# A change to a kernel

A Trainium2 kernel in Tile. Each change is traced through the code before it is run; then its result is given, and at the end why.

## The inputs

From the reference program:

~~~python
D_MODEL = 1024
BATCH = 1
SEQ = 512
DEPTH = 1
GRID_W = 64
CTX_LEN = 256
MIX_W = D_MODEL
NA_HEADS = 8
NA_HEAD_DIM = 64
NA_W = NA_HEADS * NA_HEAD_DIM
NA_KH = 8
NA_KW = 16
SGU_GROUPS = 8
SGU_W = MIX_W - NA_W
SGU_GROUP_DIM = SGU_W // SGU_GROUPS
SGU_CHUNK = 128
IN_COLS = 3 * NA_W + 2 * SGU_W
N_GROUPS = 4
EXPERTS_PER_GROUP = 4
N_EXPERTS = N_GROUPS * EXPERTS_PER_GROUP
TOP_K = 2
D_EXPERT = D_MODEL // 2
N_MOD = 6
EPS = 1e-6
DEPTH_2 = 2
D_MIX = D_MODEL
D_CONV = D_MIX // 4
D_LRU = D_MIX // 4
D_ATTN = D_MIX // 2
CONV_KERNEL = 31
LRU_HEADS = 4
LRU_HEAD_DIM = D_LRU // LRU_HEADS
LRU_CONV = 4
LRU_C = 8.0
HEAD_DIM = 64
N_Q_HEADS = D_ATTN // HEAD_DIM
N_KV_HEADS = 2
GQA_REP = N_Q_HEADS // N_KV_HEADS
KV_DIM = N_KV_HEADS * HEAD_DIM
WINDOW = 128
BLOCK = 128
REL_BUCKETS = 32
REL_MAX_DIST = 128
D_FF = 2816
ALPHA = (2.0 * DEPTH_2) ** 0.25
BETA = (8.0 * DEPTH_2) ** -0.25
LN_EPS = 1e-5
D_IN = 2 * D_CONV + 2 * D_LRU + D_ATTN + 2 * KV_DIM
def setup_inputs(seed=0):
    out = dict(first_inputs(seed))
    for name, value in second_inputs(seed + 1).items():
        if name != "x":
            out[name + "_2"] = value
    return out
def setup_inputs(seed=0):
    import zlib
    import numpy as np
    out = dict(_drawn_inputs(seed))
    spreads = {}
    factors = {'q_gain': 8.0,
     'k_gain': 8.0,
     'rpb': 8.0,
     'sgu_ln': 200.0,
     'sgu_b': 200.0,
     'out_gain': 16.587,
     'rg_b': 200.0,
     're_b': 200.0,
     'conv_dw_b_2': 8.0,
     'conv_ln_g_2': 3.138,
     'conv_ln_b_2': 8.0,
     'lru_conv_b_2': 3.857,
     'lru_ba_2': 64.0,
     'lru_bx_2': 31.638,
     'attn_sinks_2': 23.436,
     'rg_w': 2.889,
     're_w': 3.533,
     'w1': 2.746,
     'rel_bias_2': 2.782}
    for name, (base, spread) in spreads.items():
        noise = np.random.default_rng([zlib.crc32(name.encode()), seed]).standard_normal(out[name].shape)
        drawn = base * np.exp(spread * noise) if base else spread * noise
        out[name] = __import__('jax').numpy.asarray(drawn.astype(out[name].dtype))
    for name, factor in factors.items():
        out[name] = (out[name] * factor).astype(out[name].dtype)
    return out
~~~

## The kernel

This version passes the check below. Parts that the changes do not touch are left out, as marked.

~~~python
from contextlib import ExitStack, contextmanager
import numpy as np
import concourse.bass as bass
from concourse import mybir
F32 = mybir.dt.float32
F32R = mybir.dt.float32r
I32 = mybir.dt.int32
AF = mybir.ActivationFunctionType
OP = mybir.AluOpType
AX = mybir.AxisListType
P = 128
D = 1024
S = 512
KD = D // P
ND = 512
# ... lines 16 to 25 left out
HALVES = (slice(0, 256), slice(256, 512))
SETS = {"natural_log_exp_and_others": (AF.Exp, AF.Ln),
        "gelu_apprx_tanh_and_others": (AF.Gelu_apprx_tanh, AF.Tanh), "silu_and_others": (AF.Silu, AF.Tanh)}
AHEAD = 210
WAIT = mybir.DependencyInfo(mybir.DependencyClass.Sync, mybir.DependencyReason.DATA)
# ... lines 31 to 37 stand in the diff
C_J = 668
C_DUM = 676
C_BASE = 678
C_SEG = 696
C_W = 776
# ... lines 43 to 47 left out
class Weights(list):
# ... lines 49 to 52 left out
class Pieces:
    def __init__(self, c, src):
        self.c, self.src = c, src
# ... lines 56 to 59 left out
class Core:
    def __init__(self, tc, stack, a):
        self.tc, self.nc, self.a = tc, tc.nc, a
        pool = lambda name, bufs, **k: stack.enter_context(tc.tile_pool(name=name, bufs=bufs, reuse_waits="tile", **k))
        self.cst = pool("cst", 1)
        self.keep = pool("keep", 1)
        self.rawp = pool("raw", 2)
        self.spl = pool("spl", 4)
        self.tmp = pool("tmp", 9)
        self.xs = pool("xs", 4)
        self.psum = None
        self.dram = pool("dram", 1, space=bass.MemoryType.DRAM)
        nc = self.nc
        self.cs = self.cst.tile([P, KD, 2], F32, name="cs")
        nc.scalar.dma_start(self.cs, a["cc"])
        self.k = self.cst.tile([P, C_W], F32, name="consts")
        nc.scalar.dma_start(self.k, a["consts"])
        self.ident = self.k[:, C_ID:C_ID + P]
        self.ones = self.k[:, C_ONE:C_ONE + P]
        self.eps6 = self.cst.tile([P, 1], F32, name="eps6")
        nc.vector.memset(self.eps6, 1e-6)
        self.eps5 = self.cst.tile([P, 1], F32, name="eps5")
        nc.vector.memset(self.eps5, 1e-5)
        self.vecs = self.cst.tile([P, a["vecs"].shape[1]], F32, name="vecs")
        nc.scalar.dma_start(self.vecs, a["vecs"])
        self.v2 = self.cst.tile([P, V_W], F32, name="vecs2")
        nc.scalar.dma_start(self.v2, a["vecs2"])
        self.tiny = self.cst.tile([P, 1], F32, name="tiny")
        nc.vector.memset(self.tiny, 1e-18)
        self.few, self.loads = 0, []
        self.more_raws()
        self.ahead = AHEAD
        self.forget_table()
    @contextmanager
    def banks(self, **tags):
        with self.tc.tile_pool(name="psum", bufs=1, space=bass.MemoryType.PSUM, reuse_waits="tile") as pool:
# ... lines 96 to 98 left out
    def ps(self, name):
        pool, tags = self.psum
        tag = name if name in tags else "any"
        return pool.tile([P, 512], F32, name=name, tag=tag, bufs=tags[tag])
    def t(self, name="t", dtype=F32, shape=(P, 512)):
        return self.tmp.tile(list(shape), dtype, name=name, tag="t")
# ... lines 105 to 115 left out
            r = pool.tile([P, 2048], F32, name="raw", tag=tag)
# ... lines 117 to 127 left out
    def chunk(self, src, n=2048, room=None):
        with self.tc.high_priority(offset=self.ahead):
            r = self.load(src, n) if src.space == bass.MemoryType.DRAM else src
            w = Weights()
            for o in range(0, n, PIECE):
                m = min(PIECE, n - o)
                if room is None:
                    h = self.spl.tile([P, PIECE], F32R, name="wh", tag="wh")
                    l = self.spl.tile([P, PIECE], F32R, name="wl", tag="wl")
                else:
                    h, l = room(o)
                self.split(h[:, :m], l[:, :m], r[:, o:o + m])
                w.append((h, l))
        return w
    def first_chunks(self, src, early):
        w = Weights()
        def step(j):
            h = self.spl.tile([P, PIECE], F32R, name="wh", tag="wh")
            l = self.spl.tile([P, PIECE], F32R, name="wl", tag="wl")
            self.split(h, l, r[j // 2][:, j % 2 * PIECE:(j % 2 + 1) * PIECE])
            w.append((h, l))
        with self.tc.high_priority(offset=self.ahead):
            r = [self.load(src[j], 2048) for j in range(2)]
            for j in range(early):
                step(j)
        return w, [lambda j=j: step(j) for j in range(early, 4)]
    def split(self, h, l, x):
        self.nc.scalar.copy(h, x)
        self.nc.vector.tensor_sub(l, x, h.bitcast(F32))
    def mm3(self, ps, ah, al, bh, bl, first, last):
        mm = self.nc.tensor.matmul
        if bl is None:
            mm(ps, al.bitcast(F32), bh, start=first, stop=False)
            mm(ps, ah.bitcast(F32), bh, start=False, stop=last)
            return
        mm(ps, al, bh, start=first, stop=False)
        mm(ps, ah, bl, start=False, stop=False)
        mm(ps, ah, bh, start=False, stop=last)
    def rstd(self, out, ssq, n, eps):
        nc = self.nc
        w = out.free_size()
        if w > 64:
            y, q = self.t("rs0")[:, :w], self.t("rs1")[:, :w]
        else:
            small = self.cst.tile([P, 2, w], F32, name="rss", tag="rss%d" % w, bufs=2)
            y, q = small[:, 0], small[:, 1]
        self.act(y, ssq, AF.Ln, bias=self.eps6 if eps == 1e-6 else self.eps5, scale=1.0 / n)
        self.act(y, y, AF.Exp, scale=-0.5)
        nc.vector.tensor_mul(q, y, y)
        nc.vector.scalar_tensor_tensor(q, ssq, n * eps, q, op0=OP.add, op1=OP.mult)
        nc.vector.tensor_scalar(q, q, -0.5 / n, 1.5, op0=OP.mult, op1=OP.add)
        nc.vector.tensor_mul(out, y, q)
# ... lines 180 to 186 left out
    def act(self, out, x, func, **more):
# ... lines 188 to 190 left out
        self.users.append(i)
    def queue(self, later, earlier):
        if earlier is not None:
            self.tc.add_manual_dep(later.ins, earlier.ins.name, QUEUED)
    def forget_table(self):
        self.tab, self.loaded, self.users = None, None, []
    def new_xs(self, name):
# ... lines 198 to 227 stand in the diff
    for k in range(KD):
        sq = c.t("sq")
        nc.scalar.square(sq[:, :n], x[:, k])
        nc.tensor.matmul(ps[:, :n], c.ones, sq[:, :n], start=k == 0, stop=k == KD - 1)
    rs = c.t("rs")
    c.rstd(rs[:, :n], ps[:, :n], D, 1e-6)
    for k in range(KD):
        nc.vector.tensor_mul(x[:, k], x[:, k], rs[:, :n])
def modulate(c, x, n, cols, cond, hi, lo):
    nc = c.nc
    for k in range(KD):
        sc, sh = cols[:, 0, k, cond:cond + 1], cols[:, 1, k, cond:cond + 1]
        h = c.t("h")[:, :n]
        nc.scalar.activation(hi(k), x[:, k], AF.Identity, bias=sh, scale=sc)
        nc.vector.tensor_scalar(h, x[:, k], sc, sh, op0=OP.mult, op1=OP.add)
        nc.vector.tensor_sub(lo(k), h, hi(k).bitcast(F32))
def head_norm(c, ps, ms, n, gain):
    rs = c.t("hrs")
    c.rstd(rs[:, :n], ms[:, :n], 64, 1e-6)
# ... lines 247 to 253 stand in the diff
        phase.enter_context(c.banks(any=8))
        cs = c.cs
        with tc.high_priority():
            for half in range(2):
                xload = nc.sync.dma_start(x[:, half * 4:half * 4 + 4], a["xT"][:, half * 4:half * 4 + 4])
        c.act(cs, cs, AF.Silu)
        nc.vector.memset(cst, 0.0)
        nc.vector.tensor_copy(cst[:, :, 0:2], cs)
        cols = c.cst.tile([P, 2, KD, 2], F32, name="cols")
        pc = c.ps("cols")
        hh, hl = c.new_xs("hh"), c.new_xs("hl")
        rms_in(c, x, S)
        with tc.tile_pool(name="early", bufs=6, reuse_waits="tile") as early, tc.issue_after(xload.ins):
            c.more_raws((early, "raw", 6), own_first=True)
# ... lines 268 to 275 stand in the diff
            ready = nc.vector.tensor_scalar_add(cols[:, 0], cols[:, 0], 1.0)
            xc = c.rawp.tile([P, KD, CTX], F32, name="xc", tag="raw")
            nc.sync.dma_start(xc, a["ctxT"])
            c.more_raws()
        R = st.enter_context(tc.tile_pool(name="attn", bufs=1, reuse_waits="tile"))
        R2 = st.enter_context(tc.tile_pool(name="attn2", bufs=4, reuse_waits="tile"))
        R3 = st.enter_context(tc.tile_pool(name="attn3", bufs=3, reuse_waits="tile"))
# ... lines 283 to 291 left out
        qh = [RQ.tile([P, 4, P], F32R, name="qh", tag="q") for _ in range(4)]
        ql = [RQ.tile([P, 4, P], F32R, name="ql", tag="q") for _ in range(4)]
        late = []
        def heads(w, xh, xl, n, gain, done):
            ps = [c.ps("ph") for _ in range(2)]
            for k in range(KD):
# ... lines 298 to 300 left out
            sq = [c.t("hsq") for _ in range(2)]
            for mm in range(2):
                nc.scalar.square(sq[mm][:, :n], ps[mm][:, :n])
            late.append((ps, sq, n, gain, done))
        def finish():
            if late:
                ps, sq, n, gain, done = late.pop()
                ms = [c.ps("hms") for _ in range(2)]
                for mm in range(2):
                    nc.tensor.matmul(ms[mm][:, :n], c.k[:, C_BLK:C_BLK + P], sq[mm][:, :n], start=True, stop=True)
                for mm in range(2):
                    done(mm, head_norm(c, ps[mm], ms[mm], n, gain)[:, :n])
        def put_q(m, v):
            c.split(qh[m].rearrange("p t (r c) -> p t r c", r=8), ql[m].rearrange("p t (r c) -> p t r c", r=8),
                    v.rearrange("p (r t c) -> p t r c", r=8, t=4))
        hch = R3.tile([P, KD, CTX], F32R, name="hch", tag="b8")
        hcl = R3.tile([P, KD, CTX], F32R, name="hcl", tag="b8")
        for half in range(2):
            w = c.chunk(a["w_q"][half])
            heads(w, lambda k: at(hh, k), lambda k: at(hl, k), S, qg, lambda mm, v, half=half: put_q(2 * half + mm, v))
            if half == 0:
# ... lines 322 to 324 left out
        for half in range(2):
            w = c.chunk(a["w_k"][half])
            heads(w, lambda k: at(hh, k), lambda k: at(hl, k), S, kg,
                  lambda mm, v, half=half: c.split(kh[:, 2 * half + mm], kl[:, 2 * half + mm], v))
            heads(w, lambda k: hch[:, k], lambda k: hcl[:, k], CTX, kg,
                  lambda mm, v, half=half: c.split(kch[:, 2 * half + mm], kcl[:, 2 * half + mm], v))
        def tokens(w, sh, sl):
            ps = c.ps("tok")
            for k in range(KD):
# ... lines 334 to 337 left out
        w = [c.chunk(a["w_v"][half]) for half in range(2)]
        for i in range(4):
            v = c.t("v")
            nc.scalar.copy(v, own(w, i))
            finish()
            nc.gpsimd.dma_start(v_dram[i * P:(i + 1) * P, :], v)
        vc = R.tile([P, 2, ND], F32, name="vc")
        for i in range(2):
            nc.scalar.copy(vc[:, i], tokens(w, lambda k: hch[:, k, i * P:(i + 1) * P], lambda k: hcl[:, k, i * P:(i + 1) * P]))
        vw = c.keep.tile([P, 4, 2, ND], F32, name="vw", tag="x")
        grid = v_dram.rearrange("(r c) n -> r c n", c=64)
# ... lines 349 to 351 left out
        gate = R3.tile([P, 4, ND], F32, name="gate", tag="b8")
        vn = R3.tile([P, 4, ND], F32, name="vn", tag="b8")
        mv = R.tile([P, 4, 2], F32, name="mv")
        og = c.vecs[:, 2:10]
        held = {}
        def weights(name):
            held["w"] = [c.chunk(a[name][half]) for half in range(2)]
        def vs_tile(i):
            if i == 0:
                weights("w_vs")
            c.act(vn[:, i], own(held["w"], i), AF.Gelu_apprx_tanh)
            bs = c.t("bs")
            nc.vector.bn_stats(bs[:, 0:6], vn[:, i])
            nc.vector.bn_aggr(mv[:, i], bs[:, 0:6])
        def u_tile(i):
            if i == 0:
                weights("w_u")
            c.act(gate[:, i], own(held["w"], i), AF.Gelu_apprx_tanh)
        def sgu_norm():
            lnb = c.t("lnb")
            nc.gpsimd.dma_start(lnb, a["sgu_ln"].partition_broadcast(P))
            c.rstd(mv[:, :, 1], mv[:, :, 1], 1, 1e-6)
# ... lines 374 to 404 stand in the diff
            sc = [c.ps("sc") for _ in range(2)]
            for part in range(2):
                for step in range(3):
                    for e in range(2):
                        pr = slice(e * 64, e * 64 + 64)
                        q = (ql, qh, qh)[step][m][pr, t]
                        if part == 0:
# ... lines 412 to 418 stand in the diff
                s = sc[e].rearrange("p (a k) -> p a k", a=2)
                nc.vector.tensor_tensor_reduce(out=s, in0=s, in1=held[m][e][:, var:4:3 - var], scale=1.0, scalar=-3e38,
                                               op0=OP.add, op1=OP.max, accum_out=s8[:, 0, e:e + 1])
            nc.vector.tensor_scalar_mul(s8[:, 1], s8[:, 0], -1.0)
            prob = []
            for e in range(2):
                prob.append(ring[(m * 8 + t * 2 + e) // 4 % 2][:, (m * 8 + t * 2 + e) % 4])
# ... lines 426 to 455 stand in the diff
                b = R2.tile([P, 4, 256], F32, name="bias", tag="bias")
                nc.gpsimd.dma_start(b[:, 0:3], a["rpb"][2 * m + e])
                nc.gpsimd.memset(b[:, 3], 0.0)
                held[m].append(b)
        for i in range(4):
            vs_tile(i)
        with tc.issue_after(ready.ins):
# ... lines 463 to 470 stand in the diff
            ring = [c.xs.tile([P, 4, 512], F32, name="ring", tag="xs") for _ in range(2)]
            ready = [(s, scores(*s)) for s in steps[:2]]
# ... lines 473 to 497 stand in the diff
            c.split(at(yh, m), at(yl, m), y)
        phase.close()
    return yh, yl
def moe_route(c, lg, R, between):
    nc = c.nc
    T = lambda name, *shape, dtype=F32: R.tile([P] + list(shape), dtype, name=name, tag=name)
    X = AX.X
    k4 = lambda o, *shape: c.k[:, o:o + shape[-1]].unsqueeze(1).to_broadcast([P] + list(shape))
    last = lambda ap, n: ap.unsqueeze(len(ap.shape)).to_broadcast(list(ap.shape) + [n])
# ... lines 507 to 520 left out
    for j, oh in enumerate((oh1, oh2)):
# ... lines 522 to 524 left out
    nc.scalar.copy(tri1[:, 0:P], c.k[:, C_TRI:C_TRI + P])
    nc.scalar.copy(tri1[:, P:2 * P], c.ones)
    both = tri1[:, 2 * P:2 * P + 5 * NE]
    nc.vector.tensor_scalar(both[:, 64:], c.ones[:, 0:NE], 0.0, None, op0=OP.mult)
    between(nc.vector.tensor_add(both[:, 0:64], A2[:, 0], A2[:, 1]))
    ps = c.ps("rank")
# ... lines 531 to 533 left out
    def chosen(v, name):
# ... lines 535 to 538 left out
        else:
            nc.vector.tensor_mul(p.rearrange("p (j i) e -> p j i e", j=2), a.rearrange("p (j i) e -> p j i e", j=2),
                                 v.unsqueeze(1).to_broadcast([P, 2, 4, NE]))
        nc.vector.tensor_reduce(o, p, axis=X, op=OP.add)
        return o
    eid = chosen(c.k[:, C_EID:C_EID + NE].unsqueeze(1), "eid")
# ... lines 545 to 571 left out
    nc.vector.scalar_tensor_tensor(rw, eid, float(P), rk, op0=OP.mult, op1=OP.add)
# ... lines 573 to 586 left out
    pt = c.ps("table")
# ... lines 588 to 611 left out
    first = T("first", FIXED, dtype=I32)
# ... lines 613 to 630 left out
    def rows(v, name):
# ... lines 632 to 635 left out
FIXED = 3
PRE = 13
class Expert:
    def __init__(self, c, R, rows, w, src, g_f, hf_dram, x_dram):
        self.c, self.R, self.rows, self.w, self.g_f, self.x_dram, self.src = c, R, rows, w, g_f, x_dram, src
        self.g = R.tile([P, D], F32, name="hg", tag="d4", bufs=10)
        c.nc.gpsimd.indirect_dma_start(out=self.g, out_offset=None, in_=hf_dram,
                                       in_offset=bass.IndirectOffsetOnAxis(ap=rows, axis=0))
# ... lines 644 to 646 left out
    def turn(self):
# ... lines 648 to 650 left out
        for half in range(2):
            ps = c.ps("gT")
            for q in range(4):
                k = half * 4 + q
                nc.tensor.transpose(ps[:, q * P:(q + 1) * P], self.g[:, k * P:(k + 1) * P], c.ident)
            l = c.t("hTl", F32R)
            c.split(h[:, half * 4:half * 4 + 4], l.rearrange("p (k n) -> p k n", k=4), ps.rearrange("p (k n) -> p k n", k=4))
            self.hT += [(h[:, half * 4 + q], l[:, q * P:(q + 1) * P]) for q in range(4)]
    def up(self, w, *twin):
        c, nc = self.c, self.c.nc
        both = [(ex, c.ps("e%d" % w)) for ex in (self,) + twin]
        for half in range(2):
            wt = self.weights(w * 2 + half)
            for ex, ps in both:
                for q in range(4):
                    k = half * 4 + q
                    c.mm3(ps, *ex.hT[k], *wt.cols(q * 512, 512), k == 0, k == 7)
        for ex, ps in both:
# ... lines 669 to 673 left out
    def hidden(self):
        c, nc = self.c, self.c.nc
        ps = c.ps("hT")
        for q in range(4):
            nc.tensor.transpose(ps[:, q * P:(q + 1) * P], self.hid[:, q * P:(q + 1) * P], c.ident)
        self.act = c.t("ah", F32R), c.t("al", F32R)
        c.split(*self.act, ps)
    def down(self, *twin):
        c, R, nc = self.c, self.R, self.c.nc
        both = [(ex, [c.ps("y%d" % w) for w in range(2)]) for ex in (self,) + twin]
        for half in range(2):
            wt = self.weights(4 + half)
            for ex, acc in both:
                ah, al = ex.act
                for q in range(2):
                    k = half * 2 + q
# ... lines 690 to 692 left out
        for ex, acc in both:
            ex.y = [R.tile([P, D], F32R if twin else F32, name="y", tag="d4", bufs=10) for _ in range(2 if twin else 1)]
            for w in range(2):
                col = slice(w * 512, w * 512 + 512)
                y = c.t("yt") if twin else ex.y[0][:, col]
                nc.vector.scalar_tensor_tensor(y, acc[w], ex.w, ex.g_f[:, col], op0=OP.mult, op1=OP.mult)
                if twin:
                    c.split(ex.y[0][:, col], ex.y[1][:, col], y)
    def scatter(self):
        self.c.nc.gpsimd.indirect_dma_start(out=self.x_dram, out_offset=bass.IndirectOffsetOnAxis(ap=self.rows, axis=0),
                                            in_=self.y[0], in_offset=None, compute_op=OP.add)
def first_rest(c, yh, yl, ada_dram, hf_dram, x_dram):
    nc, tc, a = c.nc, c.tc, c.a
    with ExitStack() as st:
        st.enter_context(c.banks(any=8))
# ... lines 708 to 716 stand in the diff
        nc.sync.dma_start(x, a["xtok"])
        rw = R.tile([P, KD, 20], F32, name="rw")
        nc.gpsimd.dma_start(rw, a["rw"])
        c.rb = R.tile([P, 20], F32, name="rb")
        nc.gpsimd.dma_start(c.rb, a["rb"].partition_broadcast(P))
# ... lines 722 to 731 left out
        def scaled(i, nh):
            col = slice(nh * 512, nh * 512 + 512)
            h = hx[i, nh] = c.t("hx")
            nc.vector.tensor_mul(h, x[:, i, col], bcs["sc_f"][:, col])
            sq = c.t("sq")
            nc.scalar.activation(sq, x[:, i, col], AF.Square, accum_out=s4[:, nh, i:i + 1])
        def norm(i):
# ... lines 739 to 741 left out
            c.rstd(f, f, D, 1e-6)
        def ready_input(i, after=None):
            hf = d4("hf")
            for nh in range(2):
                col = slice(nh * 512, nh * 512 + 512)
                c.queue(nc.vector.scalar_tensor_tensor(hf[:, col], hx[i, nh], scale[:, i:i + 1], bcs["sh_f"][:, col],
                                                       op0=OP.mult, op1=OP.add), after)
            nc.scalar.dma_start(hf_dram[i * P:(i + 1) * P, :], hf)
        def router(g, nh, h):
            ps = c.ps("hfT")
            for q in range(4):
                nc.tensor.transpose(ps[:, q * P:(q + 1) * P], h[:, q * P:(q + 1) * P], c.ident)
            hT = c.t("hT")
            nc.scalar.copy(hT, ps)
# ... lines 756 to 758 left out
        bias = R.tile([P, 20], F32, name="bias")
# ... lines 760 to 763 left out
        for nh in range(2):
            col = slice(nh * 512, nh * 512 + 512)
            acc = [c.ps("wo") for _ in range(4)]
            for half in range(2):
                w = c.chunk(a["w_out"][nh, half])
                for i in range(4):
                    tok = slice(i * P, (i + 1) * P)
                    for q in range(4):
                        k = order[half * 4 + q]
                        c.mm3(acc[i], at(yh, k)[:, tok], at(yl, k)[:, tok], *w.cols(q * 512, 512),
# ... lines 774 to 776 left out
                        nc.vector.tensor_mul(t, acc[i], bcs["g_a"][:, col])
# ... lines 778 to 804 left out
        first, places, more, ids = moe_route(c, lg, R, lambda i: ready_input(3, i))
# ... lines 806 to 816 left out
        def overflow():
            tables, _ = (c.loaded, c.users), c.forget_table()
# ... lines 819 to 836 left out
        ready = [place(e) for e in range(3)]
# ... lines 838 to 875 left out
        first, steps = c.first_chunks(a["w_gu"][0], 2)
        hots = []
        for ex in ready[NE - 1:]:
            row = c.cst.tile([P, 1], F32, name="row", tag="row", bufs=2)
            nc.vector.tensor_copy(row, ex.rows)
            hot = c.t("hot", F32R)
            for i in range(4):
                nc.vector.tensor_scalar(hot[:, i * P:(i + 1) * P], c.k[:, C_IOTA:C_IOTA + P], float(i * P),
                                        row, op0=OP.add, op1=OP.is_equal)
# ... lines 885 to 896 left out
class Norm:
    def __init__(self, c, x, col, nxt, early):
        self.c, self.x, self.col, self.out, self.nxt, self.early = c, x, col, None, nxt, early
        self.S, self.Q = c.t("S"), c.t("Q")
    def add(self, d, y, sl=slice(0, S), hurry=False):
        with self.c.tc.high_priority(offset=150 if hurry else 0):
            self.sums(d, y, sl)
    def sums(self, d, y, sl):
# ... lines 905 to 915 left out
    def finish(self, sl):
        c, nc, x = self.c, self.c.nc, self.x
        last = self.nxt is None
        steps = []
# ... lines 920 to 924 left out
        mu, rs = self.mu[:, sl], self.rs[:, sl]
        with c.tc.high_priority(offset=150 if sl == HALVES[1] else 0):
# ... lines 927 to 950 left out
    nc.tensor.matmul(pS, c.ones, s, start=True, stop=True)
    nc.tensor.matmul(pQ, c.ones, q, start=True, stop=True)
# ... lines 953 to 957 left out
    ps = [c.ps("ft") for _ in range(4)]
# ... lines 959 to 965 left out
    ps = []
# ... lines 967 to 971 left out
def ffn(c, x, xh, xl, w, i, nxt):
    nc, tc, a = c.nc, c.tc, c.a
    with tc.tile_pool(name="ffn", bufs=1, reuse_waits="tile") as R:
# ... lines 975 to 981 left out
        ps = first_tiles(c, w, xh, xl)
# ... lines 983 to 997 left out
def softplus_cols(c):
    nc = c.nc
    T = lambda name: c.cst.tile([P, 4], F32, name=name, tag="sp", bufs=6)
# ... lines 1001 to 1009 left out
    for _ in range(4):
# ... lines 1011 to 1024 left out
def mixer(c, x, xh, xl, w, i, nxt):
    nc, tc, a = c.nc, c.tc, c.a
    v2 = c.v2
    with ExitStack() as st:
        R = st.enter_context(tc.tile_pool(name="mix", bufs=1, reuse_waits="tile"))
# ... lines 1030 to 1094 left out
        for t, ps in enumerate(project(2)):
# ... lines 1096 to 1098 left out
        ps = project(6)
# ... lines 1100 to 1111 left out
        for m, ps in enumerate(project(4)):
# ... lines 1113 to 1115 left out
        yh, yl = c.new_xs("yh"), c.new_xs("yl")
        def scores(h, n):
            lo = 1 if n == 0 else 0
            w = 256 - lo * P
            tok, key = slice(n * P, (n + 1) * P), slice((n - 1 + lo) * P, (n + 1) * P)
            sm = c.cst.tile([P, 4, 2, 2], F32, name="sm", tag="sm", bufs=3)
            sc = [c.ps("sc") for _ in range(2)]
            for e in range(2):
                for step in range(3):
                    for g in range(2):
                        pr = slice(g * 64, g * 64 + 64)
                        q, k = ((ql, kh), (qh, kl), (qh, kh))[step]
                        nc.tensor.matmul(sc[g][:, e * 256:e * 256 + w], q[2 * h + e][pr, tok], k[pr, key], start=step == 0, stop=step == 2)
            for g in range(2):
                for e in range(2):
                    s = sc[g][:, e * 256:e * 256 + w]
                    nc.vector.tensor_tensor_reduce(out=s, in0=s, in1=bt[:, g * 4 + 2 * h + e, lo * P:], scale=1.0, scalar=-3e38,
                                                   op0=OP.add, op1=OP.max, accum_out=sm[:, 3, g, e:e + 1])
            h2 = slice(2 * h, 2 * h + 2)
            nc.vector.scalar_tensor_tensor(sm[:, 0], sm[:, 3], -1.0, nsink[:, :, h2], op0=OP.mult, op1=OP.min)
            nc.vector.tensor_add(sm[:, 2], sm[:, 0], sink[:, :, h2])
            prob = []
            for g in range(2):
                prob.append(R.tile([P, S], F32, name="p", tag="p", bufs=6))
                for e in range(2):
                    c.act(prob[g][:, e * 256:e * 256 + w], sc[g][:, e * 256:e * 256 + w], AF.Exp,
                                         bias=sm[:, 0, g, e:e + 1], accum_out=sm[:, 1, g, e:e + 1])
            c.act(sm[:, 2], sm[:, 2], AF.Exp)
            nc.vector.tensor_add(sm[:, 1], sm[:, 1], sm[:, 2])
            nc.vector.reciprocal(sm[:, 3], sm[:, 1])
            for g in range(2):
                for e in range(2):
                    v = prob[g][:, e * 256:e * 256 + w]
                    if steps.index((h, n)) < 0:
                        nc.scalar.mul(v, v, sm[:, 3, g, e:e + 1])
                    else:
                        nc.vector.tensor_scalar_mul(v, v, sm[:, 3, g, e:e + 1])
            return prob
        def values(h, n, prob):
            lo = 1 if n == 0 else 0
            tok = slice(n * P, (n + 1) * P)
            pt = []
            for g in range(2):
                pT = c.ps("pT")
                for kt in range(lo, 2):
                    for e in range(2):
                        src = e * 256 + (kt - lo) * P
                        nc.tensor.transpose(pT[:, (kt * 2 + e) * P:(kt * 2 + e + 1) * P], prob[g][:, src:src + P], c.ident)
                pt.append(c.t("pt"))
                nc.scalar.copy(pt[g][:, lo * 256:], pT[:, lo * 256:])
            po = c.ps("po")
            for kt in range(lo, 2):
                for g in range(2):
                    nc.tensor.matmul(po[g * 64:g * 64 + 64, 0:256], vt[:, n - 1 + kt, g * 64:g * 64 + 64],
                                     pt[g][:, kt * 256:kt * 256 + 256], start=kt == lo, stop=kt == 1)
            c.split(yh[1][:, 2 * h:2 * h + 2, tok], yl[1][:, 2 * h:2 * h + 2, tok],
                    po[:, 0:256].rearrange("p (e q) -> p e q", e=2))
# ... lines 1173 to 1179 left out
        steps = [(h, n) for h in range(2) for n in range(4)]
        ready = [(s, scores(*s)) for s in steps[:2]]
# ... lines 1182 to 1186 left out
        def first_out(part, tiles=range(4), sl=slice(0, S)):
# ... lines 1188 to 1190 left out
        for j in range(8):
# ... lines 1192 to 1199 left out
            s, prob = ready.pop(0)
# ... lines 1201 to 1213 left out
        for t in range(2):
            T = th[t]
# ... lines 1216 to 1229 left out
            lru.append(m2("hs"))
            nc.vector.tensor_tensor_scan(lru[t], u, q, 0.0, op0=OP.mult, op1=OP.add)
        mu, rs = m2("cmu"), m2("crs")
        token_stats(c, Sc, Qc, 2 * P, mu, rs, c.ps("pS"), c.ps("pQ"))
        first_out(early, range(2, 4))
        w.append(w3)
        split = [[c.ps("yo") for _ in range(2)] for _ in range(2)]
        out = lambda q, sl: split[q - 4][sl == HALVES[1]][:, sl] if q in (4, 5) else yo[q][:, sl]
        for sl in HALVES:
            first_out(early, range(4, 6), sl)
        for t in range(2):
            nc.vector.tensor_sub(acc[:, t], acc[:, t], mu)
            nc.vector.tensor_mul(acc[:, t], acc[:, t], rs)
        for t in range(2):
            c.act(gb[t], gb[t], AF.Gelu_apprx_tanh)
            nc.vector.scalar_tensor_tensor(lru[t], lru[t], 0.5, gb[t], op0=OP.mult, op1=OP.mult)
            c.split(at(yh, 2 + t), at(yl, 2 + t), lru[t])
        for t in range(2):
            s = c.t("s")
            c.act(s, acc[:, t], AF.Tanh, bias=lnh[:, 0, t:t + 1], scale=lnh[:, 1, t:t + 1])
            nc.scalar.activation(acc[:, t], acc[:, t], AF.Identity, bias=lnh[:, 0, t:t + 1], scale=lnh[:, 1, t:t + 1])
            nc.vector.scalar_tensor_tensor(acc[:, t], s, 1.0, acc[:, t], op0=OP.add, op1=OP.mult)
            c.split(at(yh, t), at(yl, t), acc[:, t])
# ... lines 1253 to 1255 left out
        w.append(c.chunk(a["w_out2"][i, 3]))
        yo += [None, None] + [c.ps("yo") for _ in range(2)]
# ... lines 1258 to 1263 left out
def second(c, x, xh, xl, w):
    gu, wi = c.a["w_gu"], c.a["w_in2"]
    phases = [(ffn, 0, gu[0]), (mixer, 0, wi[0]), (ffn, 1, gu[1]), (ffn, 2, gu[2]), (mixer, 1, wi[1]), (ffn, 3, gu[3])]
    with c.banks(any=6,yo0=2):
        for j, (phase, i, _) in enumerate(phases):
# ... lines 1269 to 1276 left out
def host(i):
    f = lambda n: np.asarray(i[n], np.float32)
    o = {}
    tT = lambda m: m.T.reshape(KD, P, -1).transpose(1, 0, 2)
    x = f("x")[0]
    o["xT"] = tT(x)
    o["xtok"] = x.reshape(4, P, D).transpose(1, 0, 2)
    o["ctxT"] = tT(f("ctx")[0])
    o["cc"] = np.stack([f("c")[0], f("c_ctx")]).reshape(2, KD, P).transpose(2, 1, 0)
    perm = [2, 3, 0, 1, 4, 5, 6, 7, 8, 9, 10, 11]
# ... lines 1287 to 1293 stand in the diff
    for n, s in (("w_v", 1024), ("w_u", 1536), ("w_vs", 2048)):
        o[n] = moving(w[:, s:s + 512], 4)
    r, cl, kr, kl = np.meshgrid(np.arange(8), np.arange(16), np.arange(8), np.arange(32), indexing="ij")
    col = lambda t: (16 * t + cl, WIN0[t] + kl)
    tabs = []
    for t in (0, 1, 3):
# ... lines 1300 to 1302 left out
        tabs.append(np.where(ok, f("rpb")[0][:, kr - r + 7, np.clip(k - q + 15, 0, 30)], np.float32(NEG)).reshape(8, P, 256))
    o["rpb"] = np.stack(tabs, 2)
    o["sgu_ln"] = f("sgu_ln")
    o["sgu_w"] = f("sgu_w")[0].transpose(2, 0, 1)
    wo = f("w_out")[0].reshape(2, 4, P, 2, 512)[::-1]
    o["w_out"] = wo.transpose(3, 0, 2, 1, 4).reshape(2, 2, P, 2048)
    o["rw"] = np.concatenate([f("rg_w")[0], f("re_w")[0].transpose(1, 0, 2).reshape(D, NE)], 1).reshape(KD, P, 20).transpose(1, 0, 2)
    o["rb"] = np.concatenate([f("rg_b")[0], f("re_b")[0].reshape(-1)])[None]
    for n in ("w1", "w3"):
        o[n] = f(n)[0].reshape(NE, 2, 4, P, DE).transpose(0, 1, 3, 2, 4).reshape(NE, 2, P, 2048)
    o["w2"] = f("w2")[0].reshape(NE, 2, 2, P, D).transpose(0, 1, 3, 2, 4).reshape(NE, 2, P, 2048)
    col = lambda n: f(n).reshape(-1, P).T
    o["w_gu"] = np.stack([f("ffn_w_gate_2").reshape(4, KD, P, NF, P), f("ffn_w_up_2").reshape(4, KD, P, NF, P)], 1) \
        .transpose(0, 4, 3, 1, 2, 5).reshape(4, NF, P, 2048)
    o["w_d"] = f("ffn_w_down_2").reshape(4, NF, P, KD, P).transpose(0, 3, 2, 1, 4).reshape(4, KD, P, NF * P)
    w = f("w_in_2")
    tiles = [w[:, :, j * P:(j + 1) * P] for j in range(8)]
    q = w[:, :, 1024:1536].reshape(2, D, 2, 4, 64).transpose(0, 1, 3, 2, 4).reshape(2, D, 4, P)
    tiles = [tiles[j] for j in (0, 2, 1, 3, 4, 5, 6, 7)] + [q[:, :, m] for m in range(4)] + [w[:, :, 1536:1664], w[:, :, 1664:1792]]
    o["w_in2"] = np.stack(tiles, 1).reshape(2, 7, 2, KD, P, P).transpose(0, 1, 4, 2, 3, 5).reshape(2, 7, P, 2048)
    w = f("w_out_2")
    w = np.concatenate([w[:, :512], w[:, 512:].reshape(2, 2, 4, 64, D).transpose(0, 2, 1, 3, 4).reshape(2, 512, D)], 1)
    for n in ("w_gu", "w_in2"):
        first = o[n][:, :2].reshape(-1, 2, P, 2, 2, 4, P).transpose(0, 4, 2, 5, 1, 3, 6)
        o[n] = np.concatenate([first.reshape(-1, 2, P, 2048), o[n][:, 2:]], 1)
    o["w_out2"] = w.reshape(2, KD, P, 4, 2, P).transpose(0, 3, 2, 4, 1, 5).reshape(2, 4, P, 2048)
    blk = np.zeros((2, 2, 2, 2, 64, 2, 64), np.float32)
    for j, n in enumerate(("lru_wa_2", "lru_wx_2")):
        v = f(n).reshape(2, 2, 2, 64, 64)
        for h in range(2):
            blk[:, j, :, h, :, h, :] = v[:, :, h]
    o["lru_w"] = blk.reshape(2, 2, 2, P, P).transpose(0, 3, 1, 2, 4)
# ... lines 1335 to 1338 left out
    o["vecs2"] = np.concatenate([
        col("ln_g_2"), col("ln_b_2"),
        f("conv_dw_w_2").reshape(2, 31, 2, P).transpose(3, 0, 2, 1).reshape(P, 124),
        col("conv_dw_b_2"), col("conv_ln_g_2"), col("conv_ln_b_2"),
        f("lru_conv_w_2").reshape(2, 4, 2, P).transpose(3, 0, 2, 1).reshape(P, 16),
        col("lru_conv_b_2"), col("lru_ba_2"), col("lru_bx_2"), col("lru_lambda_2"),
        np.broadcast_to(f("attn_sinks_2").reshape(1, 16), (P, 16))], 1)
    two = lambda v: np.concatenate([v, v])[:, None]
    o["vecs"] = np.concatenate([two(f("q_gain")[0]), two(f("k_gain")[0]), f("out_gain")[0].reshape(KD, P).T, f("sgu_b")[0].T,
                                b_ada[:4].reshape(16, P).T], 1)
    k = np.zeros((P, C_W), np.float32)
    k[:, C_ID:C_ID + P] = np.eye(P)
    k[:, C_ONE:C_ONE + P] = 1
# ... lines 1352 to 1360 stand in the diff
    k[:, C_J:C_J + NOV + 1] = np.arange(NOV + 1)
    k[:, C_DUM] = S + np.arange(P)
    k[:, C_SEG:C_SEG + 80] = np.arange(80) % 4 > 0
    o["consts"] = k
# ... lines 1365 to 1367 left out
        c = Core(tc, st, a)
        first_block_out = first_block(c)
        second(c, *first_block_out)
def first_block(c):
# ... lines 1372 to 1382 stand in the diff
    import concourse.tile as tile
    from concourse.bass_utils import run_bass_kernel_spmd
    arrays = host(inputs)
    nc = bacc.Bacc("TRN2", target_bir_lowering=False, num_devices=1)
    a = {n: nc.dram_tensor("in_" + n, v.shape, mybir.dt.from_np(v.dtype), kind="ExternalInput").ap() for n, v in arrays.items()}
    a["o"] = nc.dram_tensor("out", (P, KD, S), F32, kind="ExternalOutput").ap()
# ... lines 1389 to 1392 left out
    return np.ascontiguousarray(o.transpose(1, 0, 2).reshape(D, S).T)[None]
~~~

## The check

Each version is built for the chip and then run in the instruction-level simulator with its race detector on. The run must end, and the outputs must be finite and agree with the reference within bounds. A version can fail by a data race, a semaphore race, a deadlock, NaN or inf, wrong values, a read of memory that it has not written, or a refusal by the build. The simulator fills memory that was never written with NaN and refuses most reads of bytes that still belong to an earlier tile. Tile gives a tile its slot at its first write; tiles of one tag take their slots in the order in which the code first writes them, while other ready work may be reordered; a deadlock over slots is found when the kernel is built.

## Change 1, to the kernel above

~~~diff
--- before.py
+++ after.py
@@ -31,7 +31,6 @@
 QUEUED = mybir.DependencyInfo(mybir.DependencyClass.NoSync, mybir.DependencyReason.DATA)
 WIN0 = (0, 8, 24, 32)
 C_ID, C_ONE, C_BLK, C_TRI, C_IOTA = 0, 128, 256, 384, 512
-C_SEL = 640
 C_SEL2 = 641
 C_TOK = 644
 C_EID = 652
@@ -198,30 +197,37 @@
         return [self.xs.tile([P, 4, 512], F32R, name=name, tag="xs") for _ in range(2)]
 def at(xs, k):
     return xs[k // 4][:, k % 4]
-def ada_row(c, cst, j, bias=None):
+def ada_row(c, cst, j, pin=lambda i: i):
     nc = c.nc
     ps = c.ps("ada")
     row = c.t("row")
-    if bias is not None:
-        nc.gpsimd.memset(row[64:128, :], 0.0)
-        nc.gpsimd.dma_start(row[96:97, :], bias)
     with c.tc.high_priority(offset=c.ahead):
         w = [c.load(c.a["w_ada"][j, half], 2048) for half in range(2)]
     for half in range(2):
         for k in range(4):
-            g = slice(k % 2 * 64, k % 2 * 64 + 64)
-            nc.tensor.matmul(ps[g, :], cst[:, half * 4 + k], w[half][:, k * 512:(k + 1) * 512],
-                             start=half == 0 and k < 2, stop=half == 1 and k > 1)
-    nc.scalar.copy(row[0:66, :], ps[0:66, :])
+            pin(nc.tensor.matmul(ps[k * 32:k * 32 + 32, :], cst[:, half * 4 + k], w[half][:, k * 512:(k + 1) * 512],
+                                 start=half == 0, stop=half == 1))
+    nc.scalar.copy(row[0:98, :], ps[0:98, :])
     return row
-def ada_store(c, cst, j, dst):
-    nc = c.nc
-    row = ada_row(c, cst, j, c.a["b_ada"][j - 4:j - 3, :])
-    ps = c.ps("adab")
-    nc.tensor.matmul(ps[0:1, :], c.k[0:97, C_SEL:C_SEL + 1], row[0:97, :], start=True, stop=True)
-    out = c.t("adao")
-    nc.scalar.copy(out[0:1, :], ps[0:1, :])
-    nc.gpsimd.dma_start(dst, out[0:1, :])
+class Condition:
+    ORDER = (4, 5, 8, 9, 6, 7, 10, 11)
+    def __init__(self, c, cst, sums_dram, rows_dram):
+        self.c, self.cst, self.sums, self.dst = c, cst, sums_dram, rows_dram
+    def chunk(self, n, pin):
+        c, nc = self.c, self.c.nc
+        row = ada_row(c, self.cst, self.ORDER[n], pin)
+        nc.gpsimd.dma_start(self.sums[n], row[0:97:32, :])
+        if n % 4 == 0:
+            self.t = c.t("sums")
+        nc.gpsimd.dma_start(self.t[n % 4 * 4:n % 4 * 4 + 4, :].rearrange("q (a p) -> q a p", a=4),
+                            self.sums[n].rearrange("a (q p) -> q a p", p=P))
+        if n % 4 == 3:
+            part = n // 4
+            out = c.t("rows")[0:16, 0:P]
+            nc.gpsimd.dma_start(out, c.a["b_ada"][part])
+            for a in range(4):
+                nc.vector.tensor_add(out, out, self.t[0:16, a * P:(a + 1) * P])
+            nc.gpsimd.dma_start(self.dst[part].rearrange("r (q p) -> (r q) p", p=P), out)
 def rms_in(c, x, n):
     nc = c.nc
     ps = c.ps("ssq")
@@ -247,7 +253,7 @@
     o = c.t("hn")
     c.nc.vector.scalar_tensor_tensor(o[:, :n], ps[:, :n], gain, rs[:, :n], op0=OP.mult, op1=OP.mult)
     return o
-def first_attention(c, x, cst, v_dram, ada_dram):
+def first_attention(c, x, cst, v_dram, sums_dram, ada_dram):
     nc, tc, a = c.nc, c.tc, c.a
     with ExitStack() as st:
         phase = ExitStack()
@@ -268,8 +274,8 @@
             for j in range(4):
                 row = ada_row(c, cst, j)
                 for q in range(4):
-                    nc.tensor.matmul(pc[:, (j * 4 + q) * 2:(j * 4 + q) * 2 + 2], row[0:66, q * P:(q + 1) * P],
-                                     c.k[0:66, C_SEL2:C_SEL2 + 2], start=True, stop=True)
+                    nc.tensor.matmul(pc[:, (j * 4 + q) * 2:(j * 4 + q) * 2 + 2], row[0:98, q * P:(q + 1) * P],
+                                     c.k[0:98, C_SEL2:C_SEL2 + 2], start=True, stop=True)
             bias = c.vecs[:, V_ADA:V_ADA + 16].unsqueeze(2).to_broadcast([P, 16, 2])
             both = cols.rearrange("p a k n -> p (a k) n")
             nc.vector.tensor_add(both, pc[:, 0:32].rearrange("p (k n) -> p k n", n=2), bias)
@@ -374,31 +380,36 @@
             for i in range(4):
                 nc.vector.tensor_scalar(vn[:, i], vn[:, i], mv[:, i, 0:1], mv[:, i, 1:2], op0=OP.subtract, op1=OP.mult)
                 nc.vector.tensor_mul(vn[:, i], vn[:, i], lnb)
-        def sgu_mix():
-            sgw = R3.tile([P, 8, P], F32, name="sgw", tag="b8")
-            nc.gpsimd.dma_start(sgw, a["sgu_w"])
-            for g in range(8):
-                po = c.ps("mix")[:, :256].rearrange("p (n d) -> p n d", n=4)
-                nc.tensor.matmul(po, sgw[:, g], vn[:, :, g * 64:(g + 1) * 64], start=True, stop=True)
+        def sgu_mix(g2):
+            if g2 == 0:
+                held["sgw"] = R3.tile([P, 8, P], F32, name="sgw", tag="b8")
+                nc.gpsimd.dma_start(held["sgw"], a["sgu_w"])
+            ps = c.ps("mix")
+            for g in range(2 * g2, 2 * g2 + 2):
+                po = ps[:, g % 2 * 256:g % 2 * 256 + 256].rearrange("p (n d) -> p n d", n=4)
+                pin(nc.tensor.matmul(po, held["sgw"][:, g], vn[:, :, g * 64:(g + 1) * 64], start=True, stop=True))
+            for g in range(2 * g2, 2 * g2 + 2):
+                po = ps[:, g % 2 * 256:g % 2 * 256 + 256].rearrange("p (n d) -> p n d", n=4)
                 go = gate[:, :, g * 64:(g + 1) * 64]
                 nc.vector.scalar_tensor_tensor(go, po, c.vecs[:, 10 + g:11 + g], go, op0=OP.add, op1=OP.mult)
+        def sgu_scale():
             ss = R.tile([P, 4], F32, name="ss")
             for i in range(4):
                 junk = c.t("junk")
                 nc.scalar.activation(junk, gate[:, i], AF.Square, accum_out=ss[:, i:i + 1])
             c.rstd(ss, ss, ND, 1e-6)
             for i in range(4):
-                nc.vector.tensor_scalar_mul(gate[:, i], gate[:, i], ss[:, i:i + 1])
-        def sgu_out():
-            held["y1"] = [c.xs.tile([P, 4, 512], F32R, name="y1", tag="xs") for _ in range(2)]
-            for m in range(4):
-                ps = c.ps("gT")
-                for i in range(4):
-                    nc.tensor.transpose(ps[:, i * P:(i + 1) * P], gate[:, i, m * P:(m + 1) * P], c.ident)
-                y = c.t("ysg")
-                nc.vector.tensor_scalar_mul(y, ps, og[:, 4 + m:5 + m])
-                c.split(held["y1"][0][:, m], held["y1"][1][:, m], y)
-        store = lambda j: ada_store(c, cst, j, ada_dram[j - 4:j - 3, :])
+                nc.scalar.mul(gate[:, i], gate[:, i], ss[:, i:i + 1])
+        def sgu_out(m):
+            if m == 0:
+                held["y1"] = [c.xs.tile([P, 4, 512], F32R, name="y1", tag="xs") for _ in range(2)]
+            ps = c.ps("gT")
+            for i in range(4):
+                pin(nc.tensor.transpose(ps[:, i * P:(i + 1) * P], gate[:, i, m * P:(m + 1) * P], c.ident))
+            h, l = held["y1"][0][:, m], held["y1"][1][:, m]
+            nc.scalar.mul(h, ps, og[:, 4 + m:5 + m])
+            nc.vector.scalar_tensor_tensor(l, ps, og[:, 4 + m:5 + m], h.bitcast(F32), op0=OP.mult, op1=OP.subtract)
+        pin = tc.keep_in_program_order
         on = []
         def scores(m, t):
             w = WIN0[t]
@@ -412,7 +423,7 @@
                             k = (kh, kl, kh)[step][pr, m].rearrange("p (r c) -> p r c", c=64)[:, :, w:w + 32]
                         else:
                             k = (kch, kcl, kch)[step][pr, m]
-                        nc.tensor.matmul(sc[e][:, part * 256:part * 256 + 256], q, k, start=step == 0, stop=step == 2)
+                        pin(nc.tensor.matmul(sc[e][:, part * 256:part * 256 + 256], q, k, start=step == 0, stop=step == 2))
             s8 = c.cst.tile([P, 4, 2], F32, name="s8", tag="s8", bufs=4)
             var = (0, 1, 1, 2)[t]
             for e in range(2):
@@ -426,30 +437,36 @@
                 c.act(prob[e], sc[e], AF.Exp, bias=s8[:, 1, e:e + 1], accum_out=s8[:, 2, e:e + 1])
             nc.vector.reciprocal(s8[:, 3], s8[:, 2])
             for e in range(2):
-                nc.vector.tensor_scalar_mul(prob[e], prob[e], s8[:, 3, e:e + 1])
+                nc.scalar.mul(prob[e], prob[e], s8[:, 3, e:e + 1])
             return prob
-        def values(m, t, prob):
-            if t == 0:
-                held["o"] = c.ps("o")
+        def turned(prob):
             pt = []
             for e in range(2):
                 pT = c.ps("pT")
                 for j in range(4):
-                    nc.tensor.transpose(pT[:, j * P:(j + 1) * P], prob[e][:, j * P:(j + 1) * P], c.ident)
+                    pin(nc.tensor.transpose(pT[:, j * P:(j + 1) * P], prob[e][:, j * P:(j + 1) * P], c.ident))
                 pt.append(c.t("pt"))
-                if e == 0:
-                    nc.scalar.copy(pt[e], pT)
-                else:
-                    nc.vector.tensor_copy(pt[e], pT)
+                nc.vector.tensor_copy(pt[e], pT)
+            return pt
+        def values(m, t, pt):
+            if t == 0:
+                held["o"] = c.ps("o")
             for j in range(4):
                 v = vw[:, t, j] if j < 2 else vc[:, j - 2]
                 for e in range(2):
-                    nc.tensor.matmul(held["o"][e * 64:e * 64 + 64, t * P:(t + 1) * P], v[:, m * P + e * 64:m * P + e * 64 + 64],
-                                     pt[e][:, j * P:(j + 1) * P], start=j == 0, stop=j == 3)
+                    pin(nc.tensor.matmul(held["o"][e * 64:e * 64 + 64, t * P:(t + 1) * P],
+                                         v[:, m * P + e * 64:m * P + e * 64 + 64],
+                                         pt[e][:, j * P:(j + 1) * P], start=j == 0, stop=j == 3))
             if t == 3:
                 on.append(RQ.tile([P, S], F32, name="on", tag="q"))
                 nc.scalar.copy(on[m].rearrange("p (r t c) -> p t r c", r=8, t=4),
                                held["o"].rearrange("p (t r c) -> p t r c", t=4, r=8))
+        def squares(m):
+            if m == 0:
+                held["msq"] = c.ps("msq")
+            sq = c.t("osq")
+            nc.scalar.square(sq, on[m])
+            pin(nc.tensor.matmul(held["msq"], c.ones, sq, start=m == 0, stop=m == 3))
         def bias(m):
             held[m] = []
             for e in range(2):
@@ -463,8 +480,14 @@
             c.sp = softplus_cols(c)
         for i in range(4):
             u_tile(i)
+            if i == 1:
+                sgu_norm()
         phase.close()
-        fill = [sgu_norm, sgu_mix] + [lambda j=j: store(j) for j in range(4, 12)]
+        cond = Condition(c, cst, sums_dram, ada_dram)
+        extra = {1 + g: [lambda g=g: sgu_mix(g)] for g in range(4)}
+        extra[5] = [sgu_scale]
+        extra.update({7 + m: [lambda m=m: sgu_out(m)] for m in range(4)})
+        extra[14] = [lambda m=m: squares(m) for m in range(3)]
         with c.banks(sc=4, pT=2, o=1, any=1):
             steps = [(m, t) for m in range(4) for t in range(4)]
             bias(0)
@@ -473,25 +496,20 @@
             for j, (m, t) in enumerate(steps):
                 if t == 0 and m < 3:
                     bias(m + 1)
-                if j % 3 != 2 and fill:
-                    fill.pop(0)()
-                if j == 13:
-                    sgu_out()
+                for f in extra.get(j, ()):
+                    f()
+                s, prob = ready.pop(0)
+                pt = turned(prob)
                 if j + 2 < 16:
-                    with tc.high_priority(offset=0):
-                        ready.append((steps[j + 2], scores(*steps[j + 2])))
-                s, prob = ready.pop(0)
-                with tc.high_priority(offset=0):
-                    values(*s, prob)
+                    ready.append((steps[j + 2], scores(*steps[j + 2])))
+                if j % 2 == 0:
+                    cond.chunk(j // 2, pin)
+                values(*s, pt)
+            squares(3)
+            rs = c.t("ors")
+            c.rstd(rs, held["msq"], ND, 1e-6)
         phase.enter_context(c.banks(any=8))
         yh, yl = [[c.xs.tile([P, 4, 512], F32R, name="y0", tag="xs"), y1] for y1 in held["y1"]]
-        msq = c.ps("msq")
-        for m in range(4):
-            sq = c.t("osq")
-            nc.vector.tensor_mul(sq, on[m], on[m])
-            nc.tensor.matmul(msq, c.ones, sq, start=m == 0, stop=m == 3)
-        rs = c.t("ors")
-        c.rstd(rs, msq, ND, 1e-6)
         for m in range(4):
             y = c.t("yna")
             nc.vector.scalar_tensor_tensor(y, on[m], og[:, m:m + 1], rs, op0=OP.mult, op1=OP.mult)
@@ -708,9 +726,9 @@
         R = st.enter_context(tc.tile_pool(name="moe", bufs=1, reuse_waits="tile"))
         d4 = lambda name: R.tile([P, D], F32, name=name, tag="d4", bufs=10)
         bcs = {}
-        for j, n in enumerate(("g_a", "sh_f", "sc_f", "g_f")):
+        for j, n in enumerate(("g_a", "sc_f", "sh_f", "g_f")):
             bcs[n] = d4(n)
-            row = ada_dram[2 * j:2 * j + 2, :].rearrange("a n -> (a n)").unsqueeze(0)
+            row = ada_dram[j // 2][j % 2 * 2:j % 2 * 2 + 2, :].rearrange("a n -> (a n)").unsqueeze(0)
             nc.gpsimd.dma_start(bcs[n], row.partition_broadcast(P))
         nc.vector.tensor_scalar_add(bcs["sc_f"], bcs["sc_f"], 1.0)
         x = c.keep.tile([P, 4, D], F32, name="xtok", tag="x")
@@ -1287,7 +1305,7 @@
     moving = lambda w, kt: w.reshape(w.shape[0] // (kt * P), kt, P, w.shape[1]).transpose(0, 2, 1, 3).reshape(-1, P, kt * w.shape[1])
     o["w_ada"] = f("w_ada")[0].reshape(2, 4, P, 12, 512).transpose(3, 0, 2, 1, 4).reshape(12, 2, P, 2048)[perm]
     b_ada = f("b_ada")[0].reshape(12, 512)[perm]
-    o["b_ada"] = b_ada[4:]
+    o["b_ada"] = b_ada[list(Condition.ORDER)].reshape(2, 16, P)
     w = f("w_in")[0]
     still = lambda w: w.reshape(KD, P, -1, 2, P).transpose(2, 1, 3, 0, 4).reshape(-1, P, 2048)
     o["w_q"], o["w_k"] = still(w[:, :512]), still(w[:, 512:1024])
@@ -1352,9 +1370,8 @@
     k[:, C_BLK:C_BLK + P] = np.kron(np.eye(2), np.ones((64, 64)))
     k[:, C_TRI:C_TRI + P] = np.triu(np.ones((P, P)), 1)
     k[:, C_IOTA:C_IOTA + P] = np.arange(P)
-    k[[0, 64, 96], C_SEL] = 1
-    k[[0, 64], C_SEL2] = 1
-    k[[1, 65], C_SEL2 + 1] = 1
+    k[0:128:32, C_SEL2] = 1
+    k[1:128:32, C_SEL2 + 1] = 1
     k[:, C_TOK:C_TOK + 8] = np.arange(8) % 4 * P + np.arange(P)[:, None] - S
     k[:, C_BASE:C_BASE + NE] = NE - 1 - np.arange(NE)
     k[:, C_EID:C_EID + NE] = np.arange(NE)
@@ -1372,11 +1389,12 @@
     v_dram = c.dram.tile([S, ND], F32, name="v_dram")
     hf_dram = c.dram.tile([S + P, D], F32, name="hf_dram")
     x_dram = c.dram.tile([S + P, D], F32, name="x_dram")
-    ada_dram = c.dram.tile([8, 512], F32, name="ada_dram")
+    ada_dram = [c.dram.tile([4, 512], F32, name="ada_dram%d" % j) for j in range(2)]
+    sums_dram = [c.dram.tile([4, 512], F32, name="sums_dram%d" % j) for j in range(8)]
     x = c.keep.tile([P, KD, S], F32, name="xT", tag="x")
     with c.tc.tile_pool(name="first", bufs=1, reuse_waits="tile") as first:
-        cst = first.tile([P, KD, 64], F32, name="cst")
-        yh, yl = first_attention(c, x, cst, v_dram, ada_dram)
+        cst = first.tile([P, KD, 32], F32, name="cst")
+        yh, yl = first_attention(c, x, cst, v_dram, sums_dram, ada_dram)
     return first_rest(c, yh, yl, ada_dram, hf_dram, x_dram)
 def kernel(**inputs):
     import concourse.bacc as bacc
~~~

### Trace

1. The hunks, in order.
 - Constants: `C_SEL` is dropped.
 - `ada_row`: four column groups of 32 partitions in one PSUM tile; 98 rows copied out; `pin` applied to the matmuls.
 - `ada_store` is replaced by `Condition`: DRAM tiles `sums[n]`, SBUF tiles "sums" and "rows" of tag "t", and the bias added at the end.
 - `first_attention`: gains `sums_dram`.
 - `cols` loop: contraction over 98 rows with `C_SEL2`.
 - SGU: `sgu_mix` puts two groups in one bank, `sgu_scale` is separate, `sgu_out(m)` uses ScalarE, and `pin = tc.keep_in_program_order`.
 - `scores`/`turned`/`values`/`squares`: pinned PE instructions; `msq` moves inside the loop's bank layout.
 - Order: `sgu_norm` after `u_tile(1)`; `extra` replaces `fill`; the main loop is rewritten.
 - `first_rest`: names reordered and `ada_dram` indexed by part.
 - Host and `first_block`: `b_ada`, selector constants, two `ada_dram` tiles, eight `sums_dram` tiles, `cst` 32 wide.

2. `ada_row` matmuls. `cst[:, half * 4 + k]` is [128, 32], so `ps[k * 32:k * 32 + 32, :]` for k = 0, 1, 2, 3 starts at partitions 0, 32, 64, 96. The Trainium skill (TensorE) lists exactly those as column tile positions. Does one group's `start` clear another's sum? Each k writes one quadrant: half 0 starts it, half 1 adds. The skill's PSUM page makes groups in different quadrants of one bank independent. Rows 0 to 97 of `ps` are all written before `nc.scalar.copy(row[0:98, :], ps[0:98, :])`. Closed.

3. Selectors. `k[0:128:32, C_SEL2] = 1` sets rows 0, 32, 64, 96, and `k[1:128:32, C_SEL2 + 1]` sets rows 1, 33, 65, 97. `cst` holds the two conditions in columns 0 and 1, so these are the four partial sums of each condition. The product over `row[0:98]` sums four partials; the other rows carry products of zero columns, finite. Columns 641 and 642 stop before `C_TOK = 644`.

4. `Condition` data path. `row[0:97:32, :]` names rows 0, 32, 64, 96, a step in dim 0 of a DMA, giving [4, 512] as `sums[n]` has. The reload gives `t[4r:4r+4]` as q, a, p = 4, 4, 128 on both sides. For n = 0, 1, 2, 3 the rows are 0:4, 4:8, 8:12, 12:16, so the sixteen rows read by `tensor_add` at n = 3 are all written. Row 4r+q matches `b_ada[list(ORDER)].reshape(2, 16, P)` and matches `"r (q p) -> (r q) p"`. Part 1 uses n = 4 to 7 with a fresh `self.t`. Nothing is unwritten.

5. Is the name order still consistent? The old rows put chunks 4,5 in g_a, 6,7 in sh_f, 8,9 in sc_f and 10,11 in g_f. `ORDER = (4, 5, 8, 9, 6, 7, 10, 11)` with `("g_a", "sc_f", "sh_f", "g_f")` and `ada_dram[j // 2][j % 2 * 2:...]` gives part 0 rows 0:2 g_a and 2:4 sc_f, part 1 rows 0:2 sh_f and 2:4 g_f. They agree. `vecs` still takes `b_ada[:4]` of the permuted array.

6. `sgu_mix`. Groups 2·g2 and 2·g2+1 lie in columns 0:256 and 256:512 of one bank, both `start=True`. The second clears written bits only, not data, and the first group is already complete; the reads follow both. `extra` keys 1 to 4 run g2 = 0 to 3, key 5 `sgu_scale`, keys 7 to 10 `sgu_out(0..3)`. `gate` is complete before it is scaled, and scaled before it is transposed. `sgu_norm` after `u_tile(1)` reads `mv` and `vn`, finished by the four `vs_tile` calls. The table management inside `act` is left out.

7. `sgu_out` operands. `nc.scalar.mul(h, ps, ...)` writes SBUF from PSUM; the VectorE operation takes one PSUM tensor, one SBUF tensor and a scalar column, so the limit of one PSUM tensor input holds. The `h` it subtracts has been written by the line before.

8. PSUM slots in the loop. `with c.banks(sc=4, pT=2, o=1, any=1)` uses all eight banks, and `ps` does `tag = name if name in tags else "any"`. "sc", "pT" and "o" have their own tags. "mix", "gT", "ada" and "msq" all fall to "any", which has one slot. At j = 1: mix(0), evacuated, no chunk. At j = 2: mix(1), evacuated by `scalar_tensor_tensor`, then "ada" for chunk 1, evacuated by the ScalarE copy. At j = 8: gT, evacuated, then ada for chunk 4. Each user's last reader comes right after its matmuls, so the single slot passes on. These trips close.

9. What holds the slot at j = 14? `extra[14]` runs `squares(0)`, `squares(1)`, `squares(2)`. `squares(0)` executes `held["msq"] = c.ps("msq")` and its matmul is the tile's first write, so "msq" takes the "any" slot. Its accesses continue: `squares(3)` runs after the loop, and `c.rstd(rs, held["msq"], ND, 1e-6)` after that. The slot cannot be released before that `rstd`'s reads.

10. Does anything else need "any" meanwhile? In the same trip, after `extra`, `if j % 2 == 0: cond.chunk(j // 2, pin)` runs with j = 14, so n = 7 and `ada_row` calls `c.ps("ada")`, again "any". Chunk 7 is a real chunk: `ORDER` has eight entries, and j = 0, 2, ..., 14 gives n = 0 to 7. Its first write is a pinned matmul, and tiles of one tag are first written in code order, so "ada" comes after "msq" and waits for its release.

11. Could `squares(3)` overtake that matmul, so that "msq" frees itself? `squares(3)` needs `on[3]`, copied in `values(3, 3, ...)` at j = 15. The chunk 7 matmuls, the `values` matmuls of j = 14 and 15 and the `squares(3)` matmul are all wrapped in `pin`, which is `tc.keep_in_program_order`. In program order on TensorE the chunk 7 matmuls stand first. So ada(7) waits for the msq release, the release waits for `rstd`, `rstd` waits for the `squares(3)` matmul, and that matmul is held behind ada(7). The circle is closed. The definition of `keep_in_program_order` is not printed; the argument rests on what its name and its use on every PE instruction here say. Were it only a preference, this argument would leave open whether `squares(3)` could run early.

12. Remaining places. `self.t` is held in one of nine "t" slots over four chunks; the other "t" tiles in the loop are short-lived, and eight slots remain for `row`, `pt`, `junk`, `osq` and the like. The "xs" tiles number the same as before: two `ring` and two `y1`, then `y0` after `ring` ends; `y1` is merely first written earlier, at j = 7. `on[0..2]` exist by j = 11, before `squares` reads them at j = 14.

13. Weighing. The arithmetic, layouts and DRAM round trips close. The fault is the single "any" bank: msq keeps it from j = 14 past the loop while chunk 7, pinned earlier in TensorE order than the end of msq, asks for it. It does not depend on timing, and a slot cycle is found when the kernel is built, before any value is computed. The forecast is a deadlock.

Verdict before the run: it deadlocks (chance of passing: 6 in 100).

### Result

The version deadlocked.

~~~text
DeadlockException: Deadlock detected!
Tile xtok_2495 (needed by I-2496, InstDMACopy from kernel.py::735) is waiting for a slot of tag 'x' of pool 'keep' (bufs=1); all of that tag's slots are held by vw_1112.
Tile raw_2518 (needed by I-2519, InstDMACopy from kernel.py::116) is waiting for a slot of tag 'raw' (without tag= or offset=, a tile's tag is its name) of pool 'raw' (bufs=2); all of that tag's slots are held by raw_2386, raw_2388.
Tile ada_2384 (needed by I-2390, InstMatmult from kernel.py::208) is waiting for a slot of tag 'any' of pool 'psum' (bufs=1); all of that tag's slots are held by msq_2360.
If the tiles on a line above must be live at the same time, raise bufs= for their tag or give some of them another tag.
  line 1407, in kernel: with tile.TileContext(nc) as tc:
~~~

## Trying a fix

Steps 9 to 11 found this: ada_2384, chunk 7's tile, waits for the one "any" bank that msq_2360 holds from `extra[14]` on. A repair must first write "msq" after chunk 7; key 15 does so without a ninth bank.

~~~diff
--- before.py
+++ after.py
@@ -488,5 +488,5 @@
         extra[5] = [sgu_scale]
         extra.update({7 + m: [lambda m=m: sgu_out(m)] for m in range(4)})
-        extra[14] = [lambda m=m: squares(m) for m in range(3)]
+        extra[15] = [lambda m=m: squares(m) for m in range(3)]
         with c.banks(sc=4, pT=2, o=1, any=1):
             steps = [(m, t) for m in range(4) for t in range(4)]
~~~

At j = 14 chunk 7 takes "any" and its ScalarE copy frees it. At j = 15 "msq" takes the bank; neither trip 15 nor the code up to `rstd` requests it again. `on[0]` to `on[2]` exist, and accumulation still runs 0 to 3. All eight banks stay allotted as before. What remains is a second fault that the early deadlock hid, in left-out table handling, the "t" slots or the DRAM round trips, which looks unlikely. Chance of passing: 88 in 100.

The patched version passed the check.

The run confirms that with `squares(0)` to `squares(2)` in trip 15 the build orders everything and the values agree in the simulator; the patched version was not run on a chip. The patch cures the fault, and all that it changes is the place of those squares in the code, from trip 14 to trip 15. The cause's "must first write "msq" after chunk 7" is too strong: a bank taken from `pT=2` for a tag of its own would also separate the two tiles.

## Why change 1 failed

The deciding rule comes from the stated check: a tile takes its slot at its first write, and tiles of one tag are first written in code order. A tile that accumulates over several trips therefore shuts its one-slot tag to every later tile until its last read, and that is a deadlock where the pinned TensorE order puts a later tile's matmuls before the matmul that ends the accumulation. In the kernel before the change, msq was taken after the loop under `any=8`, where other slots were free.

On a chip. The build stops while the instructions are being ordered, so no program exists and nothing reaches a chip.

The trace in hindsight. Steps 9 to 11 decided it, with steps 8 and 10 giving the one slot and chunk 7 as n = 7 at j = 14. Step 11 rested on the unprinted definition of `keep_in_program_order`; the deadlock fits strict ordering, though the message does not name the `squares(3)` matmul. The open doubt there, that `squares(3)` might run early and free the slot, did not come true. The patched version leaves the sums, selectors and row layouts of steps 2 to 7 as the change wrote them, and its pass shows that they give right values in the simulator. It also keeps the "sums" tile held over four chunks, so the slot count of step 12 held in the build.

To carry over. When a change moves an accumulator that lives over several loop trips into a bank tag with one slot, list every later user of that tag before its last read, and check whether a pinned engine order, a data dependence or the first-write order of another tag puts one of them in front of the instruction that ends it.
